# A change to a kernel

A Trainium2 kernel in raw Bass. Each change is traced through the code before it is run; then its result is given, and at the end why.

## The inputs

From the reference program:

~~~python
D_MODEL = 1024
BATCH = 1
SEQ = 512
DEPTH = 2
DEC_BATCH = 8
DEC_SEQ = 16
PAST_LEN = 256
CHUNK = 64
Q_BLOCK = 128
EPS = 1e-6
FOX_HEADS = 6
FOX_DIM = 64
FOX_W = FOX_HEADS * FOX_DIM
DSA_HEADS = 4
DSA_DIM = 64
DSA_W = DSA_HEADS * DSA_DIM
IDX_HEADS = 8
IDX_DIM = 32
TOPK_MAX = 256
MLA_HEADS = 6
MLA_Q_LORA = 256
MLA_KV_LORA = 128
MLA_NOPE = 64
MLA_ROPE = 32
MLA_V = 64
MLA_W = MLA_HEADS * MLA_V
ROPE_THETA = 10000.0
REL_BUCKETS = 32
REL_MAX_DIST = 128
D_FF = -(-8 * D_MODEL // (3 * 256)) * 256
IN_SPLITS = (FOX_W, FOX_W, FOX_W, FOX_HEADS,
             DSA_W, DSA_DIM, DSA_DIM, IDX_HEADS * IDX_DIM, IDX_DIM, IDX_HEADS,
             MLA_Q_LORA, MLA_KV_LORA, MLA_ROPE)
D_IN = sum(IN_SPLITS)
kernel_name = 'hybrid_streaming_encoder_step'
~~~

The reference program's inputs, by name, type and shape:

~~~text
x_prompt: float32 [1, 512, 1024]
x_sample: float32 [8, 16, 1024]
cache_fox_k: float32 [2, 8, 256, 6, 64]
cache_fox_v: float32 [2, 8, 256, 6, 64]
cache_fox_logf: float32 [2, 8, 256, 6]
cache_dsa_k: float32 [2, 8, 256, 64]
cache_dsa_v: float32 [2, 8, 256, 64]
cache_idx_k: float32 [2, 8, 256, 32]
cache_mla_ckv: float32 [2, 8, 256, 128]
cache_mla_kpe: float32 [2, 8, 256, 32]
rel_bias: float32 [32, 4]
norm_mix: float32 [2, 1024]
w_in: float32 [2, 1024, 2254]
fox_gq: float32 [2, 64]
fox_gk: float32 [2, 64]
fox_bf: float32 [2, 6]
dsa_gq: float32 [2, 64]
dsa_gk: float32 [2, 64]
idx_gk: float32 [2, 32]
mla_gqa: float32 [2, 256]
mla_wqb: float32 [2, 256, 576]
mla_gqn: float32 [2, 64]
mla_gqr: float32 [2, 32]
mla_gkv: float32 [2, 128]
mla_gkr: float32 [2, 32]
mla_wkvb: float32 [2, 128, 768]
mla_gkn: float32 [2, 64]
w_fox_out: float32 [2, 384, 1024]
w_dsa_out: float32 [2, 256, 1024]
w_mla_out: float32 [2, 384, 1024]
w_gate: float32 [2, 1024, 3072]
w_o: float32 [2, 1024, 1024]
norm_ffn: float32 [2, 1024]
w_ffn_in: float32 [2, 1024, 5632]
w_ffn_out: float32 [2, 2816, 1024]
~~~

## The kernel

This version passes the check below. Parts that the changes do not touch are left out, as marked.

~~~python
from contextlib import ExitStack
import concourse.bass as bass
from concourse import mybir
F32 = mybir.dt.float32
F32R = mybir.dt.float32r
BF16 = mybir.dt.bfloat16
ALU = mybir.AluOpType
ACT = mybir.ActivationFunctionType
AX = mybir.AxisListType
P = 128
D, DEPTH, SEQ, DECB, DECT, PAST = 1024, 2, 512, 8, 16, 256
FH, DH, MH, IH = 6, 4, 6, 8
HD, IDM, ROPE = 64, 32, 32
QL, KVL = 256, 128
DFF = 2816
TT = (SEQ + DECB * DECT) // P
PT_TILES = SEQ // P
NTOK = TT * P
HALF = NTOK // 2
KD = D // P
MD = HD + ROPE
EPS = 1e-6
K_PROMPT = min(256, SEQ // 4)
K_SAMPLE = min(256, (PAST + DECT) // 4)
PAD = -K_SAMPLE % 8
NEG, FILL, PICKED, PICK_AT, HUGE = -1e30, -3.0e38, -3.3e38, -3.2e38, 3.0e38
IDX_SCALE = float(IDM) ** -0.5 * float(IH) ** -0.5
GROUPS = [(1158, 384), (1542, 296), (0, 384), (384, 384), (768, 390), (1838, 416)]
FF_GROUPS = [8, 8, 6]
C_IN = 0
C_GATE = C_IN + 4 * len(GROUPS)
C_O = C_GATE + 4 * KD
C_FF = C_O + 8
CHUNKS = C_FF + sum(3 * k for k in FF_GROUPS)
CONST = {}
# ... lines 36 to 40 left out
NCONST = _at
MASK = {}
# ... lines 43 to 46 left out
NMASK = _at
GAIN = {}
# ... lines 49 to 53 left out
NGAIN = _at
FOX_ITEMS = [("fox", h, t) for h in range(FH) for t in range(PT_TILES)] + [("foxs", None, b) for b in range(DECB)]
MLA_ITEMS = [("mla", h, t) for h in range(MH) for t in range(PT_TILES)] + [("mlas", None, b) for b in range(DECB)]
DSA_ITEMS = [("dsa", h, t) for t in range(PT_TILES) for h in range(DH)] + [("dsas", None, b) for b in range(DECB)]
I_FOX, I_MLA, I_DSA = 0, len(FOX_ITEMS), len(FOX_ITEMS) + len(MLA_ITEMS)
ALL_ITEMS = FOX_ITEMS + MLA_ITEMS + DSA_ITEMS
N_ITEMS = len(ALL_ITEMS)
I_FOXS, I_MLAS, I_DSAS = I_MLA - DECB, I_DSA - DECB, N_ITEMS - DECB
IX_JOBS = [(t, h) for t in range(PT_TILES - 1, 0, -1) for h in range(IH)]
PICKS = [("s", r, r == (K_SAMPLE + PAD) // 8 - 1) for r in range((K_SAMPLE + PAD) // 8)] \
    + [(t, r, r == K_PROMPT // 8 - 1) for t in range(PT_TILES - 1, 0, -1) for r in range(K_PROMPT // 8)]
SIDE = [[] for _ in range(N_ITEMS + 4)]
# ... lines 66 to 85 left out
_ORDER = ("index_sum", "mlas_values", "mla_turn", "mlas_turn", "mla_norm", "mlas_norm", "mla_expand", "mlas_keys", "mla_latent",
# ... lines 87 to 89 left out
_JOBS_OF = {"mlas_values": 2, "mla_turn": 4, "mlas_turn": 2, "mla_expand": 4, "mlas_keys": 2, "mla_latent": 1,
            "mlas_latent": 1, "foxs": 3, "dsas_turn": 1, "index": 1}
JOB, JOBS = {}, 0
DSA_ORDER = [TT - 1] + list(range(PT_TILES))
# ... lines 94 to 99 left out
ROOT, ROOT_WIDTHS = {}, []
# ... lines 101 to 106 left out
RSLOT = 4
class Signal:
    def __init__(self, sem, per_layer=0, credit=0):
        self.sem, self.per_layer, self.credit = sem, per_layer, credit
    def at(self, layer, n):
        return layer * self.per_layer + (self.credit + n)
def build_program(nc, io):
    ctx = ExitStack()
    with ctx:
        def sig(name, per_layer=0, credit=0):
            return Signal(ctx.enter_context(nc.semaphore(name)), per_layer, credit)
        top = [704]
        def take(nbytes):
            at = top[0]
            top[0] += (nbytes + 31) // 32 * 32
            return at
        def place(name, shape, off, dt=F32):
            return nc.alloc_sbuf_tensor_at(name, shape, dt, offset=off)
# ... lines 125 to 180 left out
        x_sb = place("x_sb", [P, TT, D], r_x)
# ... lines 182 to 283 left out
        def cst(name, a=0, b=None, rows=P):
            at, w = CONST[name]
            return consts[0:rows, at + a:at + (w if b is None else b)]
        def msk(name, a=0, b=None, rows=P):
            at, w = MASK[name]
            return masks[0:rows, at + a:at + (w if b is None else b)]
        def gn(name):
            at, w = GAIN[name]
            return gains[:, at:at + w]
        ps = ctx.enter_context(nc.psum_tensor("ps", [P, 8, 512], F32))
        ident = cst("ident")
        STORED = 16 * TT
        chunk_landed = [sig(f"chunk_landed{k}", 16 * CHUNKS // 2) for k in range(2)]
        hi_made, lo_made, w_used = sig("hi_made", CHUNKS), sig("lo_made", CHUNKS, 2), sig("w_used", CHUNKS, 2)
# ... lines 298 to 306 left out
        tile_done, proj_out = sig("tile_done", row_groups * (TT - 1)), sig("proj_out", len(GROUPS) * TT)
        x_added = sig("x_added", (2 + 2 * len(FF_GROUPS)) * TT, TT)
# ... lines 309 to 330 left out
        def rows_bcast(ap, n):
            return bass.AP(tensor=ap.tensor, offset=ap.offset, ap=[list(ap.ap[0]), [0, n]] + [list(x) for x in ap.ap[1:]])
        def cols_bcast(ap, n):
            return bass.AP(tensor=ap.tensor, offset=ap.offset, ap=[list(x) for x in ap.ap] + [[0, n]])
        def stepped(ap, step, n):
            return bass.AP(tensor=ap.tensor, offset=ap.offset, ap=[list(ap.ap[0]), [step, n], list(ap.ap[-1])])
        def item_shape(i):
            kind, h, t = ALL_ITEMS[i]
            rows = {"foxs": 96, "mlas": 96, "dsas": DH * DECT}.get(kind, P)
            blocks = t + 1 if rows == P else PAST // P + 1
            return kind, h, t, rows, blocks, blocks * P
        def output_parts(i):
            kind, h, t, rows, _, _ = item_shape(i)
            bank = 4 + i % 2
            if rows == P:
                r = slice(HD * (h % 2), HD * (h % 2) + HD)
                return [(r, h // 2, slice(t * P, (t + 1) * P), ps[r, bank, 0:P])]
            pairs = rows // 32
            cols = slice(SEQ + DECT * t, SEQ + DECT * t + DECT)
            return [(slice(HD * e, HD * e + HD), slice(0, pairs), cols,
                     stepped(ps[HD * e:HD * e + HD, bank, DECT * e:DECT * e + DECT], 2 * DECT, pairs)) for e in range(2)]
        SCALE = {"fox": HD ** -0.5, "mla": MD ** -0.5, "dsa": HD ** -0.5}
# ... lines 353 to 356 left out
        def out_rows(name, layer, t):
            if t < PT_TILES:
                a = io["p_" + name]
                return a[layer, 0, t * P:(t + 1) * P]
            a = io["s_" + name]
            return a.rearrange("l b s h d -> l (b s) h d")[layer] if len(a.shape) == 5 else a.rearrange("l b s d -> l (b s) d")[layer]
        def norm_bank(q, j):
            return 2 + j % 3 if q else 6 + j % 2
        block = ctx.enter_context(nc.Block())
        def own_wait(eng, tick):
            eng.sem_inc(tick.sem, 1)
        @block.sync
        def _(sp):
            sp.dma_start(onehot[:, :], io["onehot"]).then_inc(tab_in.sem, 16)
            sp.dma_start(relb[:, :, :], io["rel_bias"]).then_inc(tab_in.sem, 16)
            for t in range(TT):
                sp.dma_start(x_sb[:, t, :], x_rows[t]).then_inc(x0_in.sem, 16)
            sp.dma_start(gnorm[:, :], io["norms"][0].partition_broadcast(P)).then_inc(gnorm_in.sem, 16)
            sp.dma_start(consts[:, :], io["consts"]).then_inc(const_in.sem, 16)
            for L in range(DEPTH):
                def chunk(c, slot, width=1024, layer=L):
                    sp.wait_ge(lo_made.sem, lo_made.at(layer, c - 1))
                    own_wait(sp, sp_tick)
                    sp.dma_start(raw[slot][:, 0:width], io["weights"][layer, c, :, 0:width]).then_inc(chunk_landed[slot].sem, 16)
                def store_x():
                    for t in range(TT):
                        sp.dma_start(y_rows[t], x_sb[:, t, :]).then_inc(y_out.sem, 16)
                if L == 0:
                    chunk(0, 0, 2 * GROUPS[0][1])
# ... lines 386 to 393 left out
                def past(name, b):
                    return io["cache_" + name][L, b].rearrange("(j p) n -> p j n", p=P)
                def all_past(name):
                    return io["cache_" + name][L].rearrange("b (j p) n -> p b j n", p=P)
# ... lines 398 to 482 left out
                for t in range(TT):
                    sp.dma_start(x_sb[:, t, :], y_rows[t]).then_inc(x_in.sem, 16)
                with sp.Fori(0, (C_O - C_GATE) // 2) as i:
                    for k in range(2):
# ... lines 487 to 497 left out
                if L + 1 < DEPTH:
                    chunk(0, 0, 2 * GROUPS[0][1], L + 1)
                    chunk(1, 1, 2 * GROUPS[0][1], L + 1)
                sp.wait_ge(x_added.sem, x_added.at(L, 8 * TT))
                own_wait(sp, sp_tick)
                store_x()
# ... lines 504 to 508 left out
        def _(pe):
            pe.sem_inc(w_used.sem, w_used.credit)
            pe.wait_ge(tab_in.sem, 32)
            for h in range(DH):
                for half in range(2):
                    mm = pe.matmul(ps[:, 2 * h + half, 0:HALF], relb[:, h, :], onehot[:, half * HALF:(half + 1) * HALF], start=True, stop=True)
            mm.then_inc(tab_done.sem, 1)
            pe.wait_ge(const_in.sem, 16)
            w_of = lambda slot: ((w_hi[slot], 0), (w_hi[slot], 1), (w_lo[slot], 0))
            for L in range(DEPTH):
                def norm_transposes(q, t):
                    pe.wait_ge(ln_xn.sem, ln_xn.at(L, TT * q + t + 1))
                    for half in range(2):
                        j = 2 * t + half
                        if j >= 3 - (q == 0):
                            pe.wait_ge(ln_lo.sem, ln_lo.at(L, 2 * TT * q + j - 1 - q))
                        for k in range(4):
                            last = pe.transpose(ps[:, norm_bank(q, j), k * P:(k + 1) * P],
                                                xn[:, t % 2, (4 * half + k) * P:(4 * half + k + 1) * P], ident)
                        last.then_inc(ln_tr.sem, 1)
                def row_chunk(c, slot, width, x_pair, k0, first, last, bank0, bank_free):
                    pe.wait_ge(lo_made.sem, lo_made.at(L, c + 1))
                    for t in range(TT):
                        if first:
                            bank_free(t)
                        for kk in range(2):
                            for n, (w, x) in enumerate(w_of(slot)):
                                mm = pe.matmul(ps[:, (bank0 + t) % 8, 0:width], x_pair[x][:, k0 + kk, t * P:(t + 1) * P],
                                               w[:, kk * width:(kk + 1) * width],
                                               start=first and kk == 0 and n == 0, stop=last and kk == 1 and n == 2)
                        if last and t < TT - 1:
                            mm.then_inc(tile_done.sem, 1)
                    mm.then_inc(w_used.sem, 1)
                h_pair, mix_pair, act_pair = (h_hi, h_lo), (mix_hi, mix_lo), (act_hi, act_lo)
                def column_tile(pair, slot, w0, nk, x_pair):
                    for kk in range(nk):
                        for n, (w, x) in enumerate(w_of(slot)):
                            for half in range(2):
                                mm = pe.matmul(ps[:, 2 * pair + half, 0:HALF],
                                               w[:, (w0 + kk) * P:(w0 + kk + 1) * P],
                                               x_pair[x][:, kk, half * HALF:(half + 1) * HALF],
                                               start=kk == 0 and n == 0, stop=kk == nk - 1 and n == 2)
                    return mm
                norm_transposes(0, 0)
                norm_transposes(0, 1)
                def proj_bank_free(n):
                    if n < TT:
                        if n + 2 < TT:
                            norm_transposes(0, n + 2)
                        pe.wait_ge(ln_lo.sem, ln_lo.at(L, 2 * n + 2))
                    if n >= 8:
                        pe.wait_ge(proj_out.sem, proj_out.at(L, n - 7))
# ... lines 561 to 564 left out
                def bank_of(j):
                    if j >= 2:
                        pe.wait_ge(tp_out.sem, tp_out.at(L, j - 1))
                    return 6 + j % 2
                def moved(j):
                    pe.wait_ge(tp_out.sem, tp_out.at(L, j))
                    own_wait(pe, pe_tick)
                def transposes(j, blocks):
                    bank = bank_of(j)
                    own_wait(pe, pe_tick)
                    for n, src in enumerate(blocks):
                        rows, cols = src.shape[0], src.shape[-1]
                        last = pe.transpose(ps[0:cols, bank, n * P:n * P + rows], src, cst("ident", 0, rows, rows))
                    last.then_inc(tp_done.sem, 1)
                def block(a, n):
                    return bass.AP(tensor=a.tensor, offset=a.offset + n * P, ap=[list(a.ap[0]), [1, P]])
                def scores(i):
# ... lines 582 to 621 left out
                    else:
# ... lines 623 to 629 left out
                        mm = pe.matmul(out, msk("rsel", HD * t, HD * (t + 1)), pen_streams[:, :], start=False, stop=True)
                    mm.then_inc(it_scores.sem, 1)
                def turn(i):
                    _, _, _, rows, blocks, _ = item_shape(i)
                    pe.wait_ge(it_norm.sem, it_norm.at(L, i + 1))
                    if i:
                        pe.wait_ge(it_pt.sem, it_pt.at(L, i))
                    if rows < 96:
                        own_wait(pe, pe_tick)
                    for j in range(blocks):
                        last = pe.transpose(ps[:, 3, j * P:j * P + rows], probs[0:rows, i % 3, j * P:(j + 1) * P],
                                            cst("ident", 0, rows, rows))
                    last.then_inc(it_tr.sem, 1)
                def values(i):
# ... lines 644 to 664 left out
                    if kind in ("foxs", "mlas"):
                        for pair in range(FH // 2):
                            for j in range(blocks):
# ... lines 668 to 671 left out
                                mm = pe.matmul(ps[:, bank, 32 * pair:32 * pair + 32], v, pt[:, j * P + 32 * pair:j * P + 32 * pair + 32],
                                               start=j == 0, stop=j == blocks - 1)
                    mm.then_inc(it_pv.sem, 1)
                def beside(kind, n):
                    if (kind, n) not in JOB:
# ... lines 677 to 696 left out
                    if kind == "mla_expand":
                        moved(JOB["mla_latent", n] + 1)
                        for half in range(2):
                            bank = bank_of(j + half)
                            for k in range(2):
                                mm = pe.matmul(ps[:, bank, 0:288], ct[:, s, k, :], wqb[:, k, 288 * half:288 * half + 288],
                                               start=k == 0, stop=k == 1)
                            mm.then_inc(tp_done.sem, 1)
                        for half in range(2):
                            bank = bank_of(j + 2 + half)
# ... lines 707 to 739 left out
                pe.wait_ge(masks_made.sem, 1)
                pe.wait_ge(proj_out.sem, proj_out.at(L, TT * (len(GROUPS) - 1)))
                pe.wait_ge(dsa_ready.sem, dsa_ready.at(L, TT))
                for t in DSA_ORDER:
# ... lines 744 to 771 left out
                for s in range(DECB + 2):
# ... lines 773 to 777 left out
                    if 1 <= s <= DECB:
# ... lines 779 to 782 left out
                        else:
                            pe.wait_ge(proj_out.sem, proj_out.at(L, TT * len(GROUPS)))
                        pe.matmul(ps[:, b % 2, 0:PAST], zi[:, b % 2, :], iktb[:, b % 2, :], start=True, stop=False)
                        pe.matmul(ps[:, b % 2, PAST:PAST + P], zi[:, b % 2, :], xt[:, 3, SEQ:NTOK], start=False, stop=True).then_inc(ix_done.sem, 1)
                    if s >= 2:
                        b = s - 2
# ... lines 789 to 811 left out
                with pe.Fori(0, KD // 2) as i:
                    for r in range(2):
                        n, p0 = 2 * i + r, 2 * r
                        c = C_GATE + 4 * n
                        G, Y = (p0 % 4, (p0 + 1) % 4, (p0 + 1) % 4), ((p0 + 2) % 4, (p0 + 3) % 4, p0 % 4)
                        for k in range(2):
                            pe.wait_ge(lo_made.sem, lo_made.at(L, c + k + 1))
                            pe.wait_ge(y_used.sem, y_used.at(L, 3 * n + k - 2))
                            column_tile(G[k], k, 0, KD, h_pair).then_inc(w_used.sem, 1)
                        pe.wait_ge(lo_made.sem, lo_made.at(L, c + 3))
                        pe.wait_ge(y_used.sem, y_used.at(L, 3 * n))
                        column_tile(Y[0], 0, 0, 3, at_fox).then_inc(y_done.sem, 1)
                        pe.wait_ge(gate_ready.sem, gate_ready.at(L, 3 * n))
                        column_tile(Y[1], 0, 3, 2, at_dsa).then_inc(y_done.sem, 1)
                        pe.wait_ge(gate_ready.sem, gate_ready.at(L, 3 * n + 1))
                        column_tile(Y[2], 0, 5, 3, at_mla).then_inc(w_used.sem, 1)
                        pe.wait_ge(lo_made.sem, lo_made.at(L, c + 4))
                        pe.wait_ge(gate_ready.sem, gate_ready.at(L, 3 * n + 2))
                        column_tile(G[2], 1, 0, KD, h_pair).then_inc(w_used.sem, 1)
                def mix_bank_free(n):
                    if n in (0, 2, 4):
                        pe.wait_ge(y_used.sem, y_used.at(L, 3 * KD - 2 + n // 2))
                    if n == 6:
                        pe.wait_ge(gate_ready.sem, gate_ready.at(L, 3 * KD))
                    if n >= 8:
                        pe.wait_ge(x_added.sem, x_added.at(L, n - 7))
                for og in range(2):
                    for k in range(4):
                        if og == 0:
                            pe.wait_ge(mix_ready.sem, mix_ready.at(L, 2 * k + 2))
                        row_chunk(C_O + 4 * og + k, k % 2, 512, mix_pair, 2 * k, k == 0, k == 3, TT * og,
                                  lambda t: mix_bank_free(TT * og + t))
                for t in range(TT):
                    norm_transposes(1, t)
                pe.wait_ge(ln_lo.sem, ln_lo.at(L, 4 * TT))
                c0, j0 = C_FF, 0
                for q, nk in enumerate(FF_GROUPS):
                    added = 2 * TT * (q + 1)
                    own_wait(pe, pe_tick)
                    with pe.Fori(0, nk // 2) as i:
                        for r in range(2):
                            c, jg = c0 + 4 * i + 2 * r, j0 + 2 * i + r
                            for u, used in ((0, silu_ready), (1, act_ready)):
                                pe.wait_ge(lo_made.sem, lo_made.at(L, c + u + 1))
                                pe.wait_ge(used.sem, used.at(L, jg - 1))
                                if q:
                                    pe.wait_ge(x_added.sem, x_added.at(L, added - 6 + 2 * (2 * r + u)))
                                column_tile((q + 2 * r + u) % 4, u, 0, KD, h_pair).then_inc(w_used.sem, 1)
                    c0, j0 = c0 + 2 * nk, j0 + nk
                    def act_bank_free(n):
                        if n == 0:
                            pe.wait_ge(act_ready.sem, act_ready.at(L, j0 - 1))
                        if n == 4:
                            pe.wait_ge(silu_ready.sem, silu_ready.at(L, j0))
                        if n >= 8:
                            pe.wait_ge(x_added.sem, x_added.at(L, added + n - 7))
                    for og in range(2):
                        for k in range(nk // 2):
# ... lines 870 to 876 left out
        def _(act):
            def copy(dst, src, scale=1.0):
                return act.activation(dst, src, ACT.Copy, scale=scale)
# ... lines 880 to 882 left out
            for L in range(DEPTH):
                def hi(c, slot, width=1024):
                    act.wait_ge(chunk_landed[slot].sem, chunk_landed[slot].at(L, 16 * landed_count(c, slot)))
                    act.wait_ge(w_used.sem, w_used.at(L, c - 1))
                    copy(w_hi[slot][:, 0:width], raw[slot][:, 0:width]).then_inc(hi_made.sem, 1)
                def landed_count(c, slot):
                    return (c - slot) // 2 + 1 if isinstance(c, int) else c_half[0]
                c_half = [None]
                def hi_loop(half, c, slot):
                    c_half[0] = half + 1
                    hi(c, slot)
                def norm_hi(q):
                    def mean_square(t):
                        if q or L:
                            act.wait_ge(x_added.sem, x_added.at(L, TT + t + 1 if q else t + 1 - TT))
                        if t:
                            act.wait_ge(ln_sum.sem, ln_sum.at(L, TT * q + t))
                        act.activation(x_squares[:, :], x_sb[:, t, :], ACT.Square, scale=D ** -0.5,
                                       accum_out=lnss[:, t:t + 1]).then_inc(ln_sum.sem, 1)
                    for t in range(3):
                        mean_square(t)
                    for j in range(2 * TT):
                        act.wait_ge(ln_tr.sem, ln_tr.at(L, 2 * TT * q + j + 1))
                        t, half = j // 2, j % 2
                        copy(h_hi[:, 4 * half:4 * half + 4, t * P:(t + 1) * P],
                             ps[:, norm_bank(q, j), :].rearrange("p (k n) -> p k n", k=4)).then_inc(ln_hi.sem, 1)
                        if half and t + 3 < TT:
                            mean_square(t + 3)
                        if q == 0 and j == 3:
                            hi(1, 1, 2 * GROUPS[0][1])
                hi(0, 0, 2 * GROUPS[0][1])
                norm_hi(0)
                if L == 0:
                    act.wait_ge(masks_in.sem, 16)
                    copy(masks[:, :], masks_f32[:, :]).then_inc(masks_made.sem, 1)
                act.wait_ge(y_out.sem, y_out.at(L, 0))
                proj = [lambda t: p_d[:, t, :], lambda t: p_i[:, t, :], lambda t: p_qk[:, t, 0:384],
                        lambda t: p_qk[:, t, 384:768], lambda t: p_v[:, t, :], lambda t: p_m[:, t, :]]
                for g, (_, width) in enumerate(GROUPS):
                    for k in range(4):
                        c = 4 * g + k + 1
                        if c > 1:
# ... lines 925 to 930 left out
                    for t in range(TT):
                        if t < TT - 1:
                            act.wait_ge(tile_done.sem, tile_done.at(L, 4 * g + t + 1))
                        else:
                            act.wait_ge(w_used.sem, w_used.at(L, 4 * g + 4))
                        copy(proj[g](t), ps[:, (TT * g + t) % 8, 0:width]).then_inc(proj_out.sem, 1)
                def move(j, make):
                    act.wait_ge(tp_done.sem, tp_done.at(L, j + 1))
                    make(ps[:, 6 + j % 2, :]).then_inc(tp_out.sem, 1)
                def heads_out(dst, n, kd, t, h0, scale=1.0):
                    return lambda b: copy(dst[0:kd, h0:h0 + n, t * P:t * P + P], b[0:kd, 0:n * P].rearrange("p (h c) -> p h c", h=n), scale)
                def as_blocks(b, n, rows=P):
                    return b[0:rows, 0:n * P].rearrange("p (k c) -> p k c", k=n)
                def exp(i):
                    kind, h, t, rows, blocks, width = item_shape(i)
                    s = i % 3
                    act.wait_ge(it_max.sem, it_max.at(L, i + 1))
                    if i >= 3:
                        act.wait_ge(it_tr.sem, it_tr.at(L, i - 2))
                    src = probs if kind[0:3] == "dsa" else ps
                    act.activation(probs[0:rows, s, 0:width], src[0:rows, s, 0:width], ACT.Exp, bias=mx[0:rows, s, 1:2],
                                   accum_out=mx[0:rows, s, 2:3]).then_inc(it_exp.sem, 1)
                def turned_out(i):
                    _, _, _, rows, blocks, _ = item_shape(i)
                    act.wait_ge(it_tr.sem, it_tr.at(L, i + 1))
                    if i >= 2:
                        act.wait_ge(it_pv.sem, it_pv.at(L, i - 1))
                    view = lambda a: a.rearrange("p (j r) -> p j r", r=P)[:, :, 0:rows]
                    copy(view(probs_t[:, i % 2, 0:blocks * P]), view(ps[:, 3, 0:blocks * P])).then_inc(it_pt.sem, 1)
                def normalise(i):
                    _, _, _, rows, blocks, width = item_shape(i)
                    act.wait_ge(it_sum.sem, it_sum.at(L, i + 1))
                    p = probs[0:rows, i % 3, 0:width]
                    copy(p, p, mx[0:rows, i % 3, 3:4]).then_inc(it_norm.sem, 1)
                def outputs_hi(i):
                    kind = item_shape(i)[0][0:3]
                    if i == 0:
                        act.wait_ge(store_fox.sem, store_fox.at(L, 3 * STORED))
                    if i == I_MLA:
                        act.wait_ge(store_mla.sem, store_mla.at(L, 2 * STORED))
                    act.wait_ge(it_pv.sem, it_pv.at(L, i + 1))
                    a_hi = {"fox": at_fox, "mla": at_mla, "dsa": at_dsa}[kind][0]
                    for r, pairs, cols, src in output_parts(i):
                        last = copy(a_hi[r, pairs, cols], src)
                    last.then_inc(it_hi.sem, 1)
                def beside(kind, n):
# ... lines 977 to 992 left out
                    if kind == "mla_expand":
                        act.wait_ge(sq_sum.sem, sq_sum.at(L, ROOT[kind, n]))
                        if n == 0:
                            act.wait_ge(ix_used.sem, ix_used.at(L, len(IX_JOBS)))
                            act.wait_ge(store_fox.sem, store_fox.at(L, 3 * STORED))
                        for half in range(2):
                            def q_parts(b):
                                copy(qa[:, s, 3 * half:3 * half + 3, :], b[:, 0:288].rearrange("p (h c) -> p h c", h=3))
                                return act.activation(sq_a[:, 288 * half:288 * half + 288], b[:, 0:288], ACT.Square)
                            move(j + half, q_parts)
                        def k_parts(b):
                            copy(ka[:, s, :, 0:HD], b[:, 0:384].rearrange("p (h c) -> p h c", h=MH))
                            return act.activation(sq_b[:, :], b[:, 0:384], ACT.Square)
# ... lines 1006 to 1017 left out
                        def new_keys(b):
                            copy(kn_mla[:, :, :], as_blocks(b, 3))
                            return copy(rope_new[:, :], b[0:ROPE, 384:512])
# ... lines 1021 to 1026 left out
                            def k_parts(b):
                                copy(k_mlas[:, s, m, :], b[:, 0:384])
                                return act.activation((sq_a, sq_b)[m][:, 0:384], b[:, 0:384], ACT.Square)
# ... lines 1030 to 1034 left out
                            def keys(b):
                                copy(ktbm[:, s, :, m * P:(m + 1) * P], as_blocks(b, 3))
                                return copy(rope_past[:, s, m * P:(m + 1) * P], b[0:ROPE, 384:512])
# ... lines 1038 to 1048 left out
                def gate_sums(b):
                    copy(fk_aug[:, :, :, HD], b[:, 0:PT_TILES * FH].rearrange("p (t h) -> p t h", t=PT_TILES), -1.0)
                    return copy(gate_new[:, :], b[0:FH, P:2 * P], -1.0)
                move(JOB["gate_sums", 0], gate_sums)
                move(JOB["weights", 0], lambda b: copy(w8[:, :], b[:, 0:DECB]))
                def fox_moves(t):
                    j = JOB["fox", t]
                    if t < PT_TILES:
                        move(j, heads_out(qt, 4, HD, t, 0, gcol[0:HD, 0:1]))
                        move(j + 1, heads_out(qt, 2, HD, t, 4, gcol[0:HD, 0:1]))
                        move(j + 2, heads_out(kt, 4, HD + 1, t, 0))
                        move(j + 3, heads_out(kt, 2, HD + 1, t, 4))
                    else:
                        move(j, lambda b: copy(qn_fox[:, :, :], as_blocks(b, 3), gcol[:, 0:1]))
                        move(j + 1, lambda b: copy(kn_fox[:, :, :], as_blocks(b, 3)))
# ... lines 1064 to 1087 left out
                act.wait_ge(it_out.sem, it_out.at(L, N_ITEMS))
                with act.Fori(0, KD // 2) as i:
                    for r in range(2):
                        n, c, half = 2 * i + r, C_GATE + 8 * i + 4 * r, C_GATE // 2 + 4 * i + 2 * r
                        for k in range(4):
                            hi_loop(half + (k + 1) // 2, c + k + 1, (k + 1) % 2)
                            if k != 2:
                                g = {0: 0, 1: 1, 3: 2}[k]
                                act.wait_ge(w_used.sem, w_used.at(L, c + k + 1))
                                act.wait_ge(y_used.sem, y_used.at(L, 3 * n + g - 2))
                                pair = {0: 2 * r, 1: 2 * r + 1, 3: 2 * r + 1}[k]
                                act.activation(halves(sg[:, g, :]), two(pair), ACT.Sigmoid).then_inc(gate_ready.sem, 1)
                with act.Fori(0, 2) as og:
                    for k in range(4):
                        hi_loop(C_O // 2 + 2 * og + (k + 1) // 2, C_O + 4 * og + k + 1, (k + 1) % 2)
                norm_hi(1)
                c0, j0 = C_FF, 0
                for q, nk in enumerate(FF_GROUPS):
                    with act.Fori(0, nk // 2) as i:
                        for r in range(2):
                            c, jg, half = c0 + 4 * i + 2 * r, j0 + 2 * i + r, c0 // 2 + 2 * i + r
                            hi_loop(half, c + 1, 1)
                            act.wait_ge(w_used.sem, w_used.at(L, c + 1))
                            act.wait_ge(act_ready.sem, act_ready.at(L, jg - 1))
                            act.activation(halves(sg[:, r, :]), two((q + 2 * r) % 4), ACT.Silu).then_inc(silu_ready.sem, 1)
                            hi_loop(half + 1, c + 2, 0)
                    c0, j0 = c0 + 2 * nk, j0 + nk
# ... lines 1115 to 1123 left out
        def _(pool):
# ... lines 1125 to 1128 left out
            for L in range(DEPTH):
                if L:
                    pool.wait_ge(w_used.sem, w_used.at(L, 0))
                pool.memset(wz[:, :, :], 0.0)
                pool.drain()
# ... lines 1134 to 1139 left out
                def norm_roots(q):
                    for t in range(TT):
                        pool.wait_ge(ln_sum.sem, ln_sum.at(L, TT * q + t + 1))
                        pool.tensor_tensor(lnss[:, t:t + 1], lnss[:, t:t + 1], eps[:, 0:1], ALU.add)
                        pool.drain()
                        pool.tensor_tensor(lnr[:, t:t + 1], lnss[:, t:t + 1], mhalf[:, 0:1], ALU.pow).then_inc(ln_root.sem, 1)
                norm_roots(0)
                for n, width in enumerate(ROOT_WIDTHS):
                    if n == 2 * TT:
                        pool.wait_ge(w_used.sem, w_used.at(L, C_GATE))
                        pool.wait_ge(h_saved.sem, h_saved.at(L, 32 * KD))
                        own_wait(pool, pool_tick)
# ... lines 1152 to 1163 left out
        def _(dve):
# ... lines 1165 to 1168 left out
                last = dve.tensor_copy(bvec[:, h, :].rearrange("p (a b) -> p a b", a=2), ps[:, 2 * h:2 * h + 2, 0:HALF])
            last.then_inc(tab_out.sem, 1)
            dve.wait_ge(x0_in.sem, 16 * TT)
            dve.wait_ge(const_made.sem, 1)
            for L in range(DEPTH):
                def step(ins):
                    dve.drain()
                    return ins
                def lo(c, slot, width=1024):
                    dve.wait_ge(hi_made.sem, hi_made.at(L, c + 1))
                    dve.tensor_tensor(w_lo[slot][:, 0:width], raw[slot][:, 0:width],
                                                   w_hi[slot][:, 0:width].bitcast(F32), ALU.subtract).then_inc(lo_made.sem, 1)
                def norm(q):
                    def rest(t):
                        for half in range(2):
                            j = 2 * t + half
                            dve.wait_ge(ln_hi.sem, ln_hi.at(L, 2 * TT * q + j + 1))
                            dst = slice(4 * half, 4 * half + 4), slice(t * P, (t + 1) * P)
                            dve.tensor_tensor(h_lo[:, dst[0], dst[1]], ps[:, norm_bank(q, j), :].rearrange("p (k n) -> p k n", k=4),
                                                         h_hi[:, dst[0], dst[1]].bitcast(F32), ALU.subtract).then_inc(ln_lo.sem, 1)
                    dve.wait_ge(gnorm_in.sem, gnorm_in.at(L, 16 * (q + 1)))
                    for t in range(TT):
                        dve.wait_ge(ln_root.sem, ln_root.at(L, TT * q + t + 1))
                        if t >= 2:
                            dve.wait_ge(ln_tr.sem, ln_tr.at(L, 2 * TT * q + 2 * t - 2))
                        dve.scalar_tensor_tensor(xn[:, t % 2, :], x_sb[:, t, :], lnr[:, t:t + 1], gnorm[:, :], ALU.mult, ALU.mult).then_inc(ln_xn.sem, 1)
                        if t:
                            rest(t - 1)
                    rest(TT - 1)
                lo(0, 0, 2 * GROUPS[0][1])
                norm(0)
                def mul(dst, a, b):
                    return dve.tensor_tensor(dst, a, b, ALU.mult)
                def roots_of(part, spans):
                    for a, b, k in spans:
                        v = ssq[:, ROOT[part] % RSLOT, a:b]
                        last = dve.tensor_scalar(v, v, k, EPS, ALU.mult, ALU.add)
                    last.then_inc(sq_sum.sem, 1)
                def sums_of(part, a, src, d):
                    n = src.shape[-1] // d
                    return dve.tensor_reduce(ssq[:, ROOT[part] % RSLOT, a:a + n], src.rearrange("p (h d) -> p h d", d=d), AX.X, ALU.add)
                def root_of(part, a, b):
                    return rsq[:, ROOT[part] % RSLOT, a:b]
                def rooted(part):
                    dve.wait_ge(sq_root.sem, sq_root.at(L, ROOT[part] + 1))
                def rope(dst, src, n, t):
                    a, b = ropet[:, 0, 0:n, :], ropet[:, 1, 0:n, :]
                    half = ROPE // 2
                    mul(a, src, rows_bcast(cst("cos", ROPE * t, ROPE * t + ROPE), n))
                    mul(b[:, :, 0:half], src[:, :, half:ROPE], rows_bcast(cst("sin", ROPE * t, ROPE * t + half), n))
                    step(mul(b[:, :, half:ROPE], src[:, :, 0:half], rows_bcast(cst("sin", ROPE * t + half, ROPE * t + ROPE), n)))
                    return dve.tensor_tensor(dst, a, b, ALU.add)
                def dsa_sums(t):
                    if t == 0:
                        dve.wait_ge(proj_out.sem, proj_out.at(L, 2 * TT))
                    mul(sq_a[:, 0:320], p_d[:, t, 0:320], p_d[:, t, 0:320])
                    step(mul(sq_a[:, 320:352], p_i[:, t, 256:288], p_i[:, t, 256:288]))
                    sums_of(("dsa", t), 0, sq_a[:, 0:320], HD)
                    step(sums_of(("dsa", t), 5, sq_a[:, 320:352], IDM))
                    roots_of(("dsa", t), [(0, 5, 1.0 / HD), (5, 6, 1.0 / IDM)])
                def dsa_norm(t):
                    rooted(("dsa", t))
                    q = p_d[:, t, 0:256].rearrange("p (h d) -> p h d", d=HD)
                    mul(q, q, cols_bcast(root_of(("dsa", t), 0, 4), HD))
                    k, ik, iw = p_d[:, t, 256:320], p_i[:, t, 256:288], p_i[:, t, 288:296]
                    dve.scalar_tensor_tensor(k, k, root_of(("dsa", t), 4, 5), gn("dgk"), ALU.mult, ALU.mult)
                    dve.tensor_scalar(iw, iw, IDX_SCALE, None, ALU.mult)
                    step(dve.scalar_tensor_tensor(ik, ik, root_of(("dsa", t), 5, 6), gn("igk"), ALU.mult, ALU.mult))
                    dve.tensor_copy(bkrep[:, t, :, :], rows_bcast(k, 2))
                    step(dve.tensor_copy(ikrep[:, t, :, :], rows_bcast(ik, 4))).then_inc(dsa_ready.sem, 1)
                def fox_sums(t):
                    if t == 0:
                        dve.wait_ge(proj_out.sem, proj_out.at(L, 4 * TT))
                    mul(sq_a[:, 0:384], p_qk[:, t, 0:384], p_qk[:, t, 0:384])
                    step(mul(sq_b[:, :], p_qk[:, t, 384:768], p_qk[:, t, 384:768]))
                    sums_of(("fox", t), 0, sq_a[:, 0:384], HD)
                    step(sums_of(("fox", t), FH, sq_b[:, :], HD))
                    roots_of(("fox", t), [(0, 12, 1.0 / HD)])
                def fox_norm(t):
                    rooted(("fox", t))
                    qk = p_qk[:, t, :].rearrange("p (h d) -> p h d", d=HD)
                    step(mul(qk, qk, cols_bcast(root_of(("fox", t), 0, 2 * FH), HD)))
                LATENT = ((0, QL, "gqa"), (QL, QL + KVL, "gkv"), (QL + KVL, QL + KVL + ROPE, "gkr"))
                def latent_sums(t):
                    if t == 0:
                        dve.wait_ge(proj_out.sem, proj_out.at(L, 6 * TT))
                    for n, (a, b, g) in enumerate(LATENT):
                        last = dve.tensor_tensor_reduce(sq_a[:, a:b], p_m[:, t, a:b], p_m[:, t, a:b], 1.0 / (b - a), EPS,
                                                        ALU.mult, ALU.add, ssq[:, ROOT["latent", t] % RSLOT, n:n + 1])
                    step(last.then_inc(sq_sum.sem, 1))
                def latent_norm(t):
                    rooted(("latent", t))
                    for n, (a, b, g) in enumerate(LATENT):
                        last = dve.scalar_tensor_tensor(p_m[:, t, a:b], p_m[:, t, a:b], root_of(("latent", t), n, n + 1), gn(g), ALU.mult, ALU.mult)
                    step(last)
                    rope(kpe[:, t:t + 1, :], p_m[:, t:t + 1, QL + KVL:QL + KVL + ROPE], 1, t).then_inc(latent_ready.sem, 1)
                    dve.drain()
# ... lines 1266 to 1285 left out
                dve.scalar_tensor_tensor(logf[:, :, :], z, 0.0, lf_t[:, 3], ALU.min, ALU.subtract).then_inc(lf_log.sem, 1)
                dve.wait_ge(w_used.sem, w_used.at(L, C_GATE))
                dve.wait_ge(h_saved.sem, h_saved.at(L, 32 * KD))
                for t in range(TT):
# ... lines 1290 to 1318 left out
                dve.tensor_copy(sdec[:, PAD:PAD + PAST], ps[:, 5, 0:PAST])
                step(dve.tensor_tensor(sdec[:, PAD + PAST:PAD + PAST + P], ps[:, 5, PAST:PAST + P], cst("fdec"), ALU.add)).then_inc(sdec_made.sem, 1)
                def maxima(i):
                    kind, h, t, rows, blocks, width = item_shape(i)
# ... lines 1323 to 1333 left out
                    if kind == "dsa" and t:
                        step(dve.tensor_tensor_reduce(src, src, pen[:, t - 1, 0:width], 1.0, -HUGE, ALU.add, ALU.max, mx[0:rows, s, 0:1]))
                        dve.tensor_scalar(mx[0:rows, s, 1:2], mx[0:rows, s, 0:1], -1.0, None, ALU.mult).then_inc(it_max.sem, 1)
                    else:
                        dve.tensor_reduce(mx[0:rows, s, 1:2], src, AX.X, ALU.max, negate=True).then_inc(it_max.sem, 1)
                def reciprocal(i):
                    rows = item_shape(i)[3]
                    dve.wait_ge(it_exp.sem, it_exp.at(L, i + 1))
                    dve.reciprocal(mx[0:rows, i % 3, 3:4], mx[0:rows, i % 3, 2:3]).then_inc(it_sum.sem, 1)
                def outputs(i):
                    kind, h, t, rows, blocks, _ = item_shape(i)
                    dve.wait_ge(it_hi.sem, it_hi.at(L, i + 1))
                    a_hi, a_lo = {"fox": at_fox, "mla": at_mla, "dsa": at_dsa}[kind[0:3]]
                    for r, pairs, cols, src in output_parts(i):
                        last = dve.tensor_tensor(a_lo[r, pairs, cols], src, a_hi[r, pairs, cols].bitcast(F32), ALU.subtract)
                    last.then_inc(it_out.sem, 1)
                def own_queries(dst, src, b):
                    for e in range(2):
                        r = slice(HD * e, HD * e + HD)
                        pairs = src.shape[1]
                        last = dve.tensor_copy(stepped(dst[r, DECT * e:DECT * e + DECT], 96 + 2 * DECT if pairs == 3 else 2 * DECT, pairs),
                                               src[r, :, SEQ + DECT * b - (NTOK - src.shape[2]):SEQ + DECT * b - (NTOK - src.shape[2]) + DECT])
                    return last
                def beside(kind, n):
                    s = n % 2
                    if kind == "index_sum":
                        t, h = IX_JOBS[n]
                        w = (t + 1) * P
                        acc, scale = pen[:, t - 1, 0:w], p_i[:, t, 288 + h:289 + h]
                        dve.wait_ge(tp_out.sem, tp_out.at(L, JOB["index", n] + 1))
                        if h == 0:
                            last = dve.tensor_scalar(acc, relu[:, s, 0:w], scale, None, ALU.mult)
# ... lines 1366 to 1443 left out
                with dve.Fori(0, KD // 2) as i:
                    for r in range(2):
# ... lines 1446 to 1455 left out
                        dve.tensor_tensor(acc, acc, term, ALU.add)
                        lo(c + 4, 0)
                        dve.drain()
                        dve.wait_ge(gate_ready.sem, gate_ready.at(L, 3 * n + 3))
                        dve.wait_ge(w_used.sem, w_used.at(L, c + 3))
                        mul(halves(term), halves(sg[:, 2, :]), two(2 * r % 4)).then_inc(y_used.sem, 1)
                        dve.wait_ge(y_used.sem, y_used.at(L, 3 * n + 3))
                        dve.tensor_tensor(acc, acc, term, ALU.add)
                        dve.drain()
                        dve.tensor_copy(mix_hi[:, n, :], acc)
                        dve.drain()
                        dve.tensor_tensor(mix_lo[:, n, :], acc, mix_hi[:, n, :].bitcast(F32), ALU.subtract).then_inc(mix_ready.sem, 1)
                def add_rows(og, index, c, bank0):
                    for t in range(TT):
                        if t < TT - 1:
                            dve.wait_ge(tile_done.sem, tile_done.at(L, index + t + 1))
                        else:
                            dve.wait_ge(w_used.sem, w_used.at(L, c + 1))
                        x = x_sb[:, t, bass.ds(og * 512, 512)]
                        dve.tensor_tensor(x, x, ps[:, (bank0 + t) % 8, :], ALU.add).then_inc(x_added.sem, 1)
                dve.wait_ge(x_in.sem, x_in.at(L, 16 * TT))
                own_wait(dve, dve_tick)
                for og in range(2):
                    for k in range(4):
                        lo(C_O + 4 * og + k + 1, (k + 1) % 2)
                    add_rows(og, 4 * len(GROUPS) + 4 * og, C_O + 4 * og + 3, TT * og)
                norm(1)
                c0, j0, d0 = C_FF, 0, 4 * len(GROUPS) + 8
                for q, nk in enumerate(FF_GROUPS):
                    with dve.Fori(0, nk // 2) as i:
                        for r in range(2):
                            c, j = c0 + 4 * i + 2 * r, 2 * i + r
                            lo(c + 1, 1)
                            lo(c + 2, 0)
                            dve.wait_ge(silu_ready.sem, silu_ready.at(L, j0 + j + 1))
                            dve.wait_ge(w_used.sem, w_used.at(L, c + 2))
                            mul(halves(ff_act[:, :]), halves(sg[:, r, :]), two((q + 2 * r + 1) % 4))
                            dve.drain()
                            dve.tensor_copy(act_hi[:, j, :], ff_act[:, :])
# ... lines 1495 to 1503 left out
                    c0, d0 = c0 + nk, d0 + 8
                dve.wait_ge(x_added.sem, x_added.at(L, 8 * TT))
def shape_constants():
    import numpy as np
# ... lines 1508 to 1512 left out
    pos = np.concatenate([np.arange(SEQ), PAST + np.tile(np.arange(DECT), DECB)]).reshape(TT, P)
# ... lines 1514 to 1539 left out
    def rows(c0, mat, widths):
        k = mat.shape[1] // (2 * P)
        for a, width in widths:
            for n in range(k):
                part = mat[:, 2 * P * n:2 * P * (n + 1), a:a + width].reshape(DEPTH, 2, P, width)
                w[:, c0, :, 0:2 * width] = part.transpose(0, 2, 1, 3).reshape(DEPTH, P, 2 * width)
                c0 += 1
    def column(c, mat, n):
        w[:, c] = mat[:, :, P * n:P * (n + 1)].reshape(DEPTH, KD, P, P).transpose(0, 2, 1, 3).reshape(DEPTH, P, 1024)
# ... lines 1549 to 1567 left out
OUTPUTS = [("y_prompt", (1, SEQ, D)), ("y_sample", (DECB, DECT, D))] + [
# ... lines 1569 to 1572 left out
def kernel(**inputs):
# ... lines 1574 to 1593 left out
    io = {n: nc.dram_tensor(f"in_{n}", a.shape, F32, kind="ExternalInput").ap() for n, a in arrays.items()}
    for n, shape in OUTPUTS:
        io[n] = nc.dram_tensor(f"out_{n}", shape, F32, kind="ExternalOutput").ap()
    io["bias_rows"] = nc.dram_tensor("bias_rows", (DH, P, NTOK), F32, kind="Internal").ap()
    io["h_parts"] = nc.dram_tensor("h_parts", (2, P, KD, NTOK), F32, kind="Internal").ap()
# ... lines 1599 to 1602 left out
~~~

## The check

Each version is built for the chip and then run in the instruction-level simulator with its race detector on. The run must end, and the outputs must be finite and agree with the reference within bounds. A version can fail by a data race, a semaphore race, a deadlock, NaN or inf, wrong values, a read of memory that it has not written, or a refusal by the build. The simulator fills memory that was never written with NaN and refuses most reads of bytes that still belong to an earlier tile.

## Change 1, to the kernel above

~~~diff
--- before.py
+++ after.py
@@ -539,6 +539,21 @@
                         if last and t < TT - 1:
                             mm.then_inc(tile_done.sem, 1)
                     mm.then_inc(w_used.sem, 1)
+                def row_chunk_pair(c, width, x_pair, k0, bank0, between):
+                    for slot in range(2):
+                        pe.wait_ge(lo_made.sem, lo_made.at(L, c + slot + 1))
+                    for t in range(TT):
+                        between(t)
+                        for slot in range(2):
+                            for kk in range(2):
+                                for n, (w, x) in enumerate(w_of(slot)):
+                                    mm = pe.matmul(ps[:, (bank0 + t) % 8, 0:width], x_pair[x][:, k0 + 2 * slot + kk, t * P:(t + 1) * P],
+                                                   w[:, kk * width:(kk + 1) * width],
+                                                   start=False, stop=slot == 1 and kk == 1 and n == 2)
+                            if t == TT - 1:
+                                mm.then_inc(w_used.sem, 1)
+                        if t < TT - 1:
+                            mm.then_inc(tile_done.sem, 1)
                 h_pair, mix_pair, act_pair = (h_hi, h_lo), (mix_hi, mix_lo), (act_hi, act_lo)
                 def column_tile(pair, slot, w0, nk, x_pair):
                     for kk in range(nk):
@@ -836,12 +851,16 @@
                     if n >= 8:
                         pe.wait_ge(x_added.sem, x_added.at(L, n - 7))
                 for og in range(2):
-                    for k in range(4):
+                    for k in range(4 - 2 * og):
                         if og == 0:
                             pe.wait_ge(mix_ready.sem, mix_ready.at(L, 2 * k + 2))
                         row_chunk(C_O + 4 * og + k, k % 2, 512, mix_pair, 2 * k, k == 0, k == 3, TT * og,
                                   lambda t: mix_bank_free(TT * og + t))
-                for t in range(TT):
+                def norm_between(t):
+                    if t >= 3:
+                        norm_transposes(1, t - 3)
+                row_chunk_pair(C_O + 6, 512, mix_pair, 4, TT, norm_between)
+                for t in range(2, TT):
                     norm_transposes(1, t)
                 pe.wait_ge(ln_lo.sem, ln_lo.at(L, 4 * TT))
                 c0, j0 = C_FF, 0
@@ -908,8 +927,11 @@
                              ps[:, norm_bank(q, j), :].rearrange("p (k n) -> p k n", k=4)).then_inc(ln_hi.sem, 1)
                         if half and t + 3 < TT:
                             mean_square(t + 3)
-                        if q == 0 and j == 3:
-                            hi(1, 1, 2 * GROUPS[0][1])
+                        if j == 3:
+                            if q == 0:
+                                hi(1, 1, 2 * GROUPS[0][1])
+                            else:
+                                hi(C_FF, 0)
                 hi(0, 0, 2 * GROUPS[0][1])
                 norm_hi(0)
                 if L == 0:
@@ -1097,9 +1119,8 @@
                                 act.wait_ge(y_used.sem, y_used.at(L, 3 * n + g - 2))
                                 pair = {0: 2 * r, 1: 2 * r + 1, 3: 2 * r + 1}[k]
                                 act.activation(halves(sg[:, g, :]), two(pair), ACT.Sigmoid).then_inc(gate_ready.sem, 1)
-                with act.Fori(0, 2) as og:
-                    for k in range(4):
-                        hi_loop(C_O // 2 + 2 * og + (k + 1) // 2, C_O + 4 * og + k + 1, (k + 1) % 2)
+                for c in range(C_O + 1, C_FF):
+                    hi(c, c % 2)
                 norm_hi(1)
                 c0, j0 = C_FF, 0
                 for q, nk in enumerate(FF_GROUPS):
@@ -1178,7 +1199,7 @@
                     dve.wait_ge(hi_made.sem, hi_made.at(L, c + 1))
                     dve.tensor_tensor(w_lo[slot][:, 0:width], raw[slot][:, 0:width],
                                                    w_hi[slot][:, 0:width].bitcast(F32), ALU.subtract).then_inc(lo_made.sem, 1)
-                def norm(q):
+                def norm(q, added=None):
                     def rest(t):
                         for half in range(2):
                             j = 2 * t + half
@@ -1187,6 +1208,9 @@
                             dve.tensor_tensor(h_lo[:, dst[0], dst[1]], ps[:, norm_bank(q, j), :].rearrange("p (k n) -> p k n", k=4),
                                                          h_hi[:, dst[0], dst[1]].bitcast(F32), ALU.subtract).then_inc(ln_lo.sem, 1)
                     dve.wait_ge(gnorm_in.sem, gnorm_in.at(L, 16 * (q + 1)))
+                    if q:
+                        for t in range(3):
+                            added(t)
                     for t in range(TT):
                         dve.wait_ge(ln_root.sem, ln_root.at(L, TT * q + t + 1))
                         if t >= 2:
@@ -1194,6 +1218,10 @@
                         dve.scalar_tensor_tensor(xn[:, t % 2, :], x_sb[:, t, :], lnr[:, t:t + 1], gnorm[:, :], ALU.mult, ALU.mult).then_inc(ln_xn.sem, 1)
                         if t:
                             rest(t - 1)
+                        if q and t + 3 < TT:
+                            added(t + 3)
+                        if q and t == 2:
+                            lo(C_FF, 0)
                     rest(TT - 1)
                 lo(0, 0, 2 * GROUPS[0][1])
                 norm(0)
@@ -1465,21 +1493,24 @@
                         dve.tensor_copy(mix_hi[:, n, :], acc)
                         dve.drain()
                         dve.tensor_tensor(mix_lo[:, n, :], acc, mix_hi[:, n, :].bitcast(F32), ALU.subtract).then_inc(mix_ready.sem, 1)
+                def add_row(og, index, c, bank0, t):
+                    if t < TT - 1:
+                        dve.wait_ge(tile_done.sem, tile_done.at(L, index + t + 1))
+                    else:
+                        dve.wait_ge(w_used.sem, w_used.at(L, c + 1))
+                    x = x_sb[:, t, bass.ds(og * 512, 512)]
+                    dve.tensor_tensor(x, x, ps[:, (bank0 + t) % 8, :], ALU.add).then_inc(x_added.sem, 1)
                 def add_rows(og, index, c, bank0):
                     for t in range(TT):
-                        if t < TT - 1:
-                            dve.wait_ge(tile_done.sem, tile_done.at(L, index + t + 1))
-                        else:
-                            dve.wait_ge(w_used.sem, w_used.at(L, c + 1))
-                        x = x_sb[:, t, bass.ds(og * 512, 512)]
-                        dve.tensor_tensor(x, x, ps[:, (bank0 + t) % 8, :], ALU.add).then_inc(x_added.sem, 1)
+                        add_row(og, index, c, bank0, t)
                 dve.wait_ge(x_in.sem, x_in.at(L, 16 * TT))
                 own_wait(dve, dve_tick)
-                for og in range(2):
-                    for k in range(4):
-                        lo(C_O + 4 * og + k + 1, (k + 1) % 2)
-                    add_rows(og, 4 * len(GROUPS) + 4 * og, C_O + 4 * og + 3, TT * og)
-                norm(1)
+                for k in range(4):
+                    lo(C_O + k + 1, (k + 1) % 2)
+                add_rows(0, 4 * len(GROUPS), C_O + 3, 0)
+                for c in range(C_O + 5, C_FF):
+                    lo(c, c % 2)
+                norm(1, lambda t: add_row(1, 4 * len(GROUPS) + 4, C_O + 7, TT, t))
                 c0, j0, d0 = C_FF, 0, 4 * len(GROUPS) + 8
                 for q, nk in enumerate(FF_GROUPS):
                     with dve.Fori(0, nk // 2) as i:
~~~

### Trace

1. The diff, hunk by hunk.
 - PE: a new `row_chunk_pair` touches banks `(bank0 + t) % 8`, `w_hi/w_lo` slots 0 and 1, `lo_made`, `w_used` and `tile_done`.
 - PE output projection: og=1 runs only k=0,1 as row chunks. The pair takes chunks 62 and 63, with `norm_transposes(1, 0)` and `(1, 1)` between tiles. The later loop starts at tile 2.
 - ACT `norm_hi`: at j=3 with q=1 there is a new `hi(C_FF, 0)`.
 - ACT: the `Fori` over og becomes `for c in range(C_O + 1, C_FF)`.
 - DVE `norm`: takes a callback `added`, called for tiles 0-2 before the loop and 3, 4 inside it, plus `lo(C_FF, 0)` at t=2.
 - DVE: `add_rows` is split into `add_row`, and the og loop is unrolled.

2. Constants. TT=5, KD=8, C_GATE=24, C_O=24+32=56, C_FF=64. `norm_bank(1, j)` is 2+j%3, so banks 2, 3, 4. og=0 uses banks 0-4; og=1 uses 5, 6, 7, 0, 1.

3. Is every chunk cast exactly once? Before, ACT made C_O+4·og+k+1 = 57..64. Now the loop makes 57..63 and `norm_hi(1)` makes 64. The FF loop still starts at `c + 1` = 65. On DVE, `lo(C_O + k + 1, ...)` gives 57..60, `range(C_O + 5, C_FF)` gives 61..63, and `norm` gives 64. The order on both engines is ascending, so the counts in `hi_made` and `lo_made` still name chunks. Slots are c%2; the old `(k + 1) % 2` for 57 is 1, which agrees. `landed_count(64, 0)` = 33, and the old `c_half` was 28+2+2+1 = 33.

4. The pair's arithmetic. Chunk 62 uses slot 0 and k-blocks 4, 5; chunk 63 uses slot 1 and blocks 6, 7. The old k=2 and k=3 had k0 = 4 and 6, so the operands are the same. `start=False` continues what chunk 60 opened with `first`. The stop falls on slot 1, kk=1, n=2. Chunks 60 and 61 have `last` false, so they raise no `tile_done`.

5. Counts. `tile_done` stands at 24+4 = 28 per layer before the pair; tiles 0-3 raise it to 29..32. `add_row(1, 28, 63, 5, t)` waits 29+t for t<4, and `w_used` 64 for t=4. At t=4 slot 0's last matmul raises `w_used` to 63 and slot 1's to 64. The counts match.

6. Can the transposes in the middle destroy sums? At t=3 `norm_transposes(1, 0)` writes banks 2 and 3 before the matmuls on bank 0. At t=4 tile 1 writes bank 4 (j=2) and bank 2 (j=3). The Trainium skill's PSUM page limits the clearing of written bits to the bank of the output. The open groups live in banks 5, 6, 7, 0, 1, disjoint from 2-4.

7. Are banks 2-4 empty by then? They held og=0 tiles 2, 3, 4. `add_rows(0, ...)` drains them before DVE reaches `norm(1)`, and its last adds are followed by the `ln_xn` increment that PE awaits: `pe.wait_ge(ln_xn.sem, ln_xn.at(L, TT * q + t + 1))`. The order does not rest on DVE issue alone: tile 0's root depends on ACT's `x_added` wait at 6, a count that includes all five og=0 adds.

8. Does the interleaving deadlock? By hand:
 - PE t=0,1,2: no transposes; `tile_done` 29, 30, 31. DVE `added(0..2)` run; `x_added` 6, 7, 8.
 - ACT `mean_square(0..2)` wait `x_added` 6, 7, 8; the roots follow on Pool.
 - DVE t=0: `ln_root` 6, xn slot 0, `ln_xn` 6, then `added(3)` waits `tile_done` 32.
 - PE t=3: `ln_xn` 6 is met; j=0,1 need no `ln_lo`. Transposes give `ln_tr` 11, 12; the matmuls give 32. `added(3)` completes; `x_added` 9.
 - ACT j=0,1: copies, then `mean_square(3)` waits `x_added` 9.
 - DVE t=1: root 7, xn slot 1, `ln_xn` 7, `rest(0)` on `ln_hi` 11, 12, then `added(4)` waits `w_used` 64.
 - PE t=4: j=2 is free; j=3 waits `ln_lo` at 10+3-1-1 = 11, which is `rest(0)`, ahead of `added(4)` on DVE. Then the last matmuls; `w_used` 64.
 - ACT j=2,3: copies, `mean_square(4)` on `x_added` 10, then `hi(64, 0)`.
 - DVE t=2: `ln_tr` at 10+4-2 = 12, xn slot 0, `rest(1)`, then `lo(64, 0)` on `hi_made` 65.
 - PE then does tiles 2-4: j=4 wants `ln_lo` 12, j=5 wants 13, both already reachable.
 Every wait points at something earlier, so no cycle arises here.

9. Is slot 0 free for chunk 64? `hi` waits `w_used.at(L, 63)`; with credit 2 that means 63 real uses, so chunk 62 is finished, which happens at PE t=4. `lo(64)` follows `hi_made` 65, so `w_lo[0]` has the same guard. The raw load of 64 waits `lo_made.at(L, 63)`, meaning lo of chunk 62; that comes before `norm(1)`. No loss.

10. Does the chain reaching the pair hold? Chunk 60 at t=3,4 waits `x_added` 1 and 2 from `add_rows(0)`, which needs only chunks 56-59. `lo(60)` precedes it. `hi(62)` waits use of chunk 60 and `hi(63)` use of 61; both are PE row chunks before the pair. The chain advances.

11. What now overlaps that did not? xn tiles 0 and 1, `h_hi` and `h_lo` columns are written before PE has finished reading `mix_hi/mix_lo` for tiles 3 and 4. Before, xn writes came after the `w_used` 64 wait of the last add. h and mix are live together in the gate loop, so those two do not share bytes. The last h reads are chunk 55's, covered by ACT's later `w_used` waits, and for DVE by `tile_done`. `x_squares` already overlapped chunk 63's matmuls before. The addresses of xn and mix lie in left-out placement lines, so xn against mix stays uncertain.

12. Is the second `gnorm` load reachable? DVE waits for `gnorm_in` ahead of `added(0)`. Its issue on SP is left out. If it stood behind chunk 66 it would need `lo(64)`, now inside `norm(1)`; behind chunk 65 or earlier it needs only lo 63. The printed lines do not settle its place.

13. x_sb: `added(3)` and `added(4)` write tiles 3, 4 while ACT squares lower tiles; `mean_square(3)` and `(4)` wait 9 and 10. DVE's xn read of tile t follows a `ln_root` that descends from that tile's add. x_sb is therefore ordered.

14. FF start. PE waits `ln_lo` 20 and `lo_made` 65 before chunk 64. The og=1 sums in banks 0, 1 and 5-7 were taken by DVE before `rest(4)`. The pair bound for banks 0, 1 is thus safe, and `add_rows` keeps its signature for the FF calls.

15. Weighing. Counts, slots, banks and the interleaved waits all close. The riskiest new access is the xn write ahead of PE's last mix reads; no printed line closes it. The riskiest new wait loop is PE at j=3, closed by `rest(t - 1)` standing before `added(t + 3)`. The forecast is a pass, with a race through a shared placement as the main residue.

Verdict before the run: it passes the check (chance of passing: 80 in 100).

### Result

The version passed the check.

## Why change 1 passed

A near version deadlocked:

~~~text
DeadlockException: Deadlock detected!
simulate(): machine quiescent with 42 timeline(s) still parked — deadlock:
  core 0 I-13334: parked on SemWait { wait: SyncWait { sync_type: semaphore, id: 123, ant_name: Some("ln_tr"), wait_mode: sem_ge_imm, wait_value: Some(14), wait_reg: None }, receive_overhead_ns: 8 }
  core 0 I-15778: parked on SemWait { wait: SyncWait { sync_type: semaphore, id: 120, ant_name: Some("ln_sum"), wait_mode: sem_ge_imm, wait_value: Some(10), wait_reg: None }, receive_overhead_ns: 35 }
[cut]
~~~

From that version to this one:

~~~diff
--- before.py
+++ after.py
@@ -1217,10 +1217,10 @@
                             dve.wait_ge(ln_tr.sem, ln_tr.at(L, 2 * TT * q + 2 * t - 2))
                         dve.scalar_tensor_tensor(xn[:, t % 2, :], x_sb[:, t, :], lnr[:, t:t + 1], gnorm[:, :], ALU.mult, ALU.mult).then_inc(ln_xn.sem, 1)
+                        if t:
+                            rest(t - 1)
                         if q and t + 3 < TT:
                             added(t + 3)
-                        if q and t == 3:
+                        if q and t == 2:
                             lo(C_FF, 0)
-                        if t:
-                            rest(t - 1)
                     rest(TT - 1)
                 lo(0, 0, 2 * GROUPS[0][1])
~~~

The easiest place to break is the fourth transposed half-tile inside `row_chunk_pair`. At t=4 `norm_between` calls `norm_transposes(1, 1)`. Its second half, j=3, reuses bank 2+3%3=2 and first waits `ln_lo` at 10+3-1-1 = 11. Only `rest(0)` raises that value. DVE at t=1 also has `added(4)`, which waits `w_used` at 64, raised by PE only after those transposes and the last tile's matmuls. `rest(t - 1)` standing before `added(t + 3)` keeps the chain open.

In the near version `added(4)` came first. DVE then waits for `w_used` 64, PE for `ln_lo` 11, and `rest(0)` is never issued: a cycle. The message fits. `ln_tr` stops at 13 (j=0, 1, 2), so a wait for 14 is ACT's at j=3; DVE's own wait for 14 belongs to t=3, which it never reaches. ACT then never runs `mean_square(4)`, so Pool waits for `ln_sum` 5+4+1 = 10. The PE and DVE waits fall in the cut part, so those two are likely rather than named.

The move of `lo(C_FF, 0)` from t=3 to t=2 is not part of this cycle: DVE stops at t=1. The rule is the code's own in-order instruction streams and counts.

On a chip. No chip run of this version is shown, and a pass in the simulator leaves that open.

The trace in hindsight. The forecast was right. Step 8 decided it: PE's j=3 wait on `ln_lo` 11 is met by `rest(0)`, "ahead of `added(4)` on DVE", and step 15 names that order as the riskiest wait loop. The near run confirms it. The result settles, for the simulator, step 11's doubt over xn against mix, whose placement lines are left out, and step 12's doubt over where SP issues the second `gnorm` load, also left out. Step 15 ranked the xn write as the riskiest access; the risk a run demonstrates is the wait loop it named second.

To carry over. When transposes of a next stage are interleaved into a matmul group, list for each PE wait inside the group the instruction that raises it, and check that its engine does not first wait for the end of that same group.
